# A change to a kernel

A Trainium2 kernel in Tile. Each change is traced through the code before it is run; then its result is given, and at the end why.

## The inputs

From the reference program:

~~~python
D_MODEL = 1024
BATCH = 1
SEQ = 1024
DEPTH = 2
ATTN_HEADS = 8
ATTN_HEAD_DIM = 64
ATTN_WIDTH = ATTN_HEADS * ATTN_HEAD_DIM
HGRN_HEADS = 4
HGRN_HEAD_DIM = 128
HGRN_WIDTH = HGRN_HEADS * HGRN_HEAD_DIM
MIX_WIDTH = ATTN_WIDTH + HGRN_WIDTH
IN_PROJ_WIDTH = 3 * ATTN_WIDTH + 4 * HGRN_WIDTH
DILATED_PATTERNS = ((128, 1), (512, 4), (2048, 16))
ROPE_THETA = 10000.0
HGRN_CHUNK = 16
MLP_HIDDEN = 4 * D_MODEL
NORM_EPS = 1e-6
MASK_VALUE = -1e30
kernel_name = 'hymba_hgrn2_dilated_swa_hybrid'
_drawn_inputs = setup_inputs
def setup_inputs(seed: int = 0) -> dict:
    key = jax.random.key(seed)
    ks = jax.random.split(key, 12)
    f32 = jnp.float32
    x = jax.random.normal(ks[0], (BATCH, SEQ, D_MODEL), f32)
    norm_mix = 1.0 + 0.02 * jax.random.normal(ks[1], (DEPTH, D_MODEL), f32)
    w_in = jax.random.normal(ks[2], (DEPTH, D_MODEL, IN_PROJ_WIDTH), f32) * D_MODEL ** -0.5
    attn_out_gain = 1.0 + 0.02 * jax.random.normal(ks[3], (DEPTH, ATTN_WIDTH), f32)
    hgrn_lb_logits = 0.1 * jax.random.normal(ks[4], (DEPTH, HGRN_WIDTH), f32)
    hgrn_out_gain = 1.0 + 0.02 * jax.random.normal(ks[5], (DEPTH, HGRN_HEAD_DIM), f32)
    w_out = jax.random.normal(ks[6], (DEPTH, MIX_WIDTH, D_MODEL), f32) * MIX_WIDTH ** -0.5
    norm_mlp = 1.0 + 0.02 * jax.random.normal(ks[7], (DEPTH, D_MODEL), f32)
    w_up = jax.random.normal(ks[8], (DEPTH, D_MODEL, MLP_HIDDEN), f32) * D_MODEL ** -0.5
    w_down = jax.random.normal(ks[9], (DEPTH, MLP_HIDDEN, D_MODEL), f32) * MLP_HIDDEN ** -0.5
    norm_final = 1.0 + 0.02 * jax.random.normal(ks[10], (D_MODEL,), f32)
    return {'x': x, 'norm_mix': norm_mix, 'w_in': w_in, 'attn_out_gain': attn_out_gain,
            'hgrn_lb_logits': hgrn_lb_logits, 'hgrn_out_gain': hgrn_out_gain,
            'w_out': w_out, 'norm_mlp': norm_mlp, 'w_up': w_up, 'w_down': w_down,
            'norm_final': norm_final}
def setup_inputs(seed=0):
    import zlib
    import numpy as np
    out = dict(_drawn_inputs(seed))
    spreads = {}
    factors = {'attn_out_gain': 40.347,
     'hgrn_lb_logits': 29.254,
     'hgrn_out_gain': 66.977,
     'norm_mlp': 9.142,
     'norm_final': 25.133}
    for name, (base, spread) in spreads.items():
        noise = np.random.default_rng([zlib.crc32(name.encode()), seed]).standard_normal(out[name].shape)
        drawn = base * np.exp(spread * noise) if base else spread * noise
        out[name] = __import__('jax').numpy.asarray(drawn.astype(out[name].dtype))
    for name, factor in factors.items():
        out[name] = (out[name] * factor).astype(out[name].dtype)
    return out
~~~

## The kernel

This version passes the check below. Parts that the changes do not touch are left out, as marked.

~~~python
import heapq
from contextlib import ExitStack
import numpy as np
import concourse.bass as bass
import concourse.tile as tile
from concourse import mybir
from concourse._compat import with_exitstack
F32 = mybir.dt.float32
F32R = mybir.dt.float32r
U32 = mybir.dt.uint32
AF = mybir.ActivationFunctionType
OP = mybir.AluOpType
D = 1024
S = 1024
L = 2
AH = 8
HH = 4
EPS = 1e-6
NEG = -1e30
KT = D // 128
NH = 2
W = 512
# ... lines 23 to 32 stand in the diff
        self.tile, self.writers, self.readers, self.left = None, [], [], 0
        self.first, self.last, self.taken = None, None, False
    def __getitem__(self, key):
        return self.tile[key]
    @property
    def t(self):
        return self.tile
class Op:
    def __init__(self, index, engines, writes, reads, emit, table, join):
        self.index, self.engines, self.emit, self.table = index, engines, emit, table
        self.bufs = list({id(b): b for b in writes + reads}.values())
        self.preds, self.succs, self.writes, self.fresh = set(), [], writes, []
        self.ready, self.start, self.on = 0.0, None, None
# ... lines 46 to 64 left out
class Program:
    LATENCY = {"PE": 210.0, "ACT": 130.0, "DVE": 130.0, "POOL": 130.0, "SP": 2000.0}
    TABLE = 1280.0
    def __init__(self):
        self.ops = []
    def op(self, eng, cost, writes, reads, emit, table=None, join=False):
        engines = eng if isinstance(eng, dict) else {eng: cost}
        self.ops.append(Op(len(self.ops), engines, list(writes), list(reads), emit, table, join))
    def order(self):
# ... lines 74 to 80 stand in the diff
            ahead.append(total)
            total += o.engines.get("PE", 0.0)
        held = {t: np.zeros(len(self.ops), np.int32) for t in free}
        for o in self.ops:
            for b in o.writes:
                if b.first == o.index:
                    held[b.tag][b.first:b.last + 1] += 1
        for t, h in held.items():
            if h.max() > free[t]:
                i = int(h.argmax())
                raise RuntimeError(f"program order itself needs {h.max()} of {t} at {[b.name for b in self.ops[i].bufs]}")
        oldest = 0
# ... lines 93 to 98 stand in the diff
        now, done, out = 0.0, 0, []
        while done < len(self.ops):
            while oldest < len(self.ops) and self.ops[oldest].start is not None:
                oldest += 1
            for e in ready:
                if busy[e] > now:
                    continue
                kept, pick, other = [], None, None
                while ready[e]:
                    item = heapq.heappop(ready[e])
                    o = item[1]
# ... lines 110 to 116 stand in the diff
                        if not b.taken:
                            need.setdefault(b.tag, []).append(b.first)
                    ok = True
                    for t, at in need.items():
                        h = held[t][oldest:max(at)]
# ... lines 122 to 128 stand in the diff
                            other = o
                        if now - o.ready < PATIENCE:
                            continue
                    pick = o
                    break
                if pick is None:
                    pick = other
                for item in kept:
                    if item[1] is not pick:
                        heapq.heappush(ready[e], item)
                if pick is None:
                    continue
                o = pick
                cost = o.engines[e]
                if e == "ACT" and o.table and o.table != table:
                    cost += self.TABLE
                    table = o.table
                o.start, o.on = now, e
                busy[e] = now + cost
                o.fresh = [b for b in o.writes if not b.taken]
                for b in o.fresh:
                    b.taken = True
                    free[b.tag] -= 1
                    held[b.tag][oldest:b.first] += 1
                out.append(o)
                seq += 1
                heapq.heappush(events, (now + cost, seq, "end", o))
# ... lines 156 to 158 left out
            now, _, kind, o = heapq.heappop(events)
            if kind == "end":
# ... lines 161 to 166 left out
                for s in o.succs:
                    lag = 0.0 if s.engines.keys() == {o.on} and o.on != "SP" else self.LATENCY[o.on]
                    s.ready = max(s.ready, now + lag)
                    s.waiting -= 1
                    if not s.waiting:
                        seq += 1
                        heapq.heappush(events, (max(now, s.ready), seq, "ready", s))
# ... lines 174 to 179 stand in the diff
    nc = tc.nc
    V, A, PE = nc.vector, nc.scalar, nc.tensor
    E = {"DVE": nc.vector, "ACT": nc.scalar, "POOL": nc.gpsimd}
    ctx.enter_context(tc.manual_schedule())
    const = ctx.enter_context(tc.tile_pool(name="const", bufs=1))
    sbuf = ctx.enter_context(tc.tile_pool(name="sbuf", bufs=1))
    psum = ctx.enter_context(tc.tile_pool(name="psum", bufs=1, space=bass.MemoryType.PSUM))
    dram = ctx.enter_context(tc.tile_pool(name="dram", bufs=1, space=bass.MemoryType.DRAM))
# ... lines 188 to 191 left out
    ident = const.tile([128, 128], F32, name="ident")
# ... lines 193 to 199 left out
    tpt = const.tile([128, 1024], F32, name="tpt")
# ... lines 201 to 204 left out
    V.memset(epst, EPS)
    def col(i):
        return colt[:, i:i + 1]
    C_MIX, C_MLP, C_FIN, C_ATT, C_HG, C_LB = 0, 16, 32, 40, 48, 50
    lg = colt[:, C_LB:C_LB + L * HH].rearrange("p (l h) -> p l h", l=L)
    lbw = const.tile([128, 8, HH], F32, name="lbw")
# ... lines 211 to 216 stand in the diff
    for l in range(L):
        V.tensor_mul(lbw[:, 1 + l], lbw[:, 3 + l], lbw[:, 6])
    V.tensor_add(lbw[:, 7], lbw[:, 1], lbw[:, 2])
    lbt = const.tile([128, 2, HH], F32, name="lbt")
    V.tensor_sub(lbt[:, 0], lbw[:, 7], lbw[:, 1])
    V.tensor_scalar(lbt[:, 1], lbt[:, 0], -1.0, 1.0, op0=OP.mult, op1=OP.add)
    prog = Program()
    op = prog.op
    def slot(name, dt=F32, shape=None):
        return Buf(name, "slot", shape or [128, W], dt)
    def bank(name, tag):
        return Buf(name, tag, [128, W], F32)
    def c_act(n):
        return 80.0 + 0.833 * n
    def c_tt(n):
        return 65.0 + 1.042 * n
    def c_ts(n):
        return 65.0 + 0.521 * n
    def c_pool(n):
        return 100.0 + 2.2 * n
    def tt(dst, a, b, kind, n=W, pool=False, extra=()):
        engines = {"DVE": c_tt(n)}
        if pool:
            engines["POOL"] = c_pool(n)
        op(engines, 0, [dst[0]], [x[0] for x in (a, b) if x[0] is not None] + list(extra),
           lambda e: E[e].tensor_tensor(dst[1](), a[1](), b[1](), op=kind))
    def whole(b):
        return b, lambda: b.t
    def act(dst, src, func, n=W, bias=0.0, scale=1.0, table=None):
        op("ACT", c_act(n), [dst], [src], lambda e: A.activation(dst.t, src.t, func, bias=bias, scale=scale), table)
    def split(hi, lo, src, n=W, pool=False, join=False):
        op("ACT", c_act(n), [hi[0]], [src[0]], lambda e: A.copy(hi[1](), src[1]()), join=join)
        engines = {"DVE": c_tt(n)}
        if pool:
            engines["POOL"] = c_pool(n)
        op(engines, 0, [lo[0]], [src[0], hi[0]],
           lambda e: E[e].tensor_tensor(lo[1](), src[1](), hi[1]().bitcast(F32), op=OP.subtract), join=join)
    def hilo(src, name, pool=False):
        hi, lo = slot(name + "h", F32R), slot(name + "l", F32R)
        split(whole(hi), whole(lo), whole(src), pool=pool)
        return hi, lo
    def load(dst, view, src, nbytes, src_buf=None, join=False):
# ... lines 259 to 273 stand in the diff
        n = len(acts)
        wh, wl = unit
        for k0 in range(0, n, 2):
            xs = [acts[k][hf] for k in range(k0, k0 + 2)]
            def emit(e, k0=k0, xs=xs):
                for j in range(2):
                    k = k0 + j
                    cs = slice(off(k), off(k) + 128)
                    xh, xl = xs[j]
                    PE.matmul(ps.t, lhsT=wh[:, cs], rhs=xh.t, start=k == 0, stop=False)
                    PE.matmul(ps.t, lhsT=wh[:, cs], rhs=xl.t, start=False, stop=False)
                    PE.matmul(ps.t, lhsT=wl[:, cs], rhs=xh.t, start=False, stop=k == n - 1)
# ... lines 286 to 290 left out
    def gemm_tok(ps, grp, acts, blk, j):
        hf, c = divmod(blk, 4)
        ts = slice(c * 128, (c + 1) * 128)
        for k0 in range(0, KT, 4):
            wh, wl = grp.unit(k0 // 4)
            xs = [acts[k][hf] for k in range(k0, k0 + 4)]
            def emit(e, k0=k0, xs=xs, wh=wh, wl=wl):
                o = ps[:, j * 256:(j + 1) * 256]
                for i in range(4):
                    cs = slice(i * 256, (i + 1) * 256)
                    xh, xl = xs[i][0][:, ts], xs[i][1][:, ts]
                    PE.matmul(o, lhsT=xh, rhs=wh[:, cs], start=k0 + i == 0, stop=False)
                    PE.matmul(o, lhsT=xl, rhs=wh[:, cs], start=False, stop=False)
                    PE.matmul(o, lhsT=xh, rhs=wl[:, cs], start=False, stop=k0 + i == KT - 1)
            op("PE", 12 * 108.0, [ps], [wh, wl] + [b for x in xs for b in x], emit)
    def rstd(srcs, n, name):
        acc = None
        for s in srcs:
            sq = slot(name + "sq")
            act(sq, s, AF.Square)
            if acc is None:
                acc = sq
            else:
                tt(whole(acc), whole(acc), whole(sq), OP.add)
        ps = bank(name + "ms", "tr")
        op("PE", 858.0, [ps], [acc], lambda e: PE.matmul(ps.t, lhsT=ones, rhs=acc.t, start=True, stop=True))
        r = slot(name + "rs")
        act(r, ps, AF.Ln, bias=epst, scale=1.0 / n, table="ln")
        act(r, r, AF.Exp, scale=-0.5, table="ln")
# ... lines 320 to 324 left out
    def norm_h(xs, gcol, name):
        hs = [[None] * NH for _ in range(KT)]
        for hf in range(NH):
            r = rstd([xs[k][hf] for k in range(KT)], D, f"{name}{hf}")
            for k in range(KT):
                t = slot(f"{name}t")
                stt(whole(t), whole(xs[k][hf]), col(gcol + k), whole(r))
                hs[k][hf] = hilo(t, f"{name}{k}_{hf}", pool=True)
# ... lines 333 to 352 stand in the diff
        if l:
            xsaved = [[None] * NH for _ in range(KT)]
            for k in range(KT):
                for hf in range(NH):
                    d, x = Buf(f"xd{k}_{hf}", "dram", [128, W], F32), xs[k][hf]
# ... lines 358 to 366 stand in the diff
                for hf in range(NH):
                    ps = bank("psf", "gemm")
                    gemm8(ps, grp[0], m, hf, hs)
                    f, k = slot("f"), slot("k")
                    act(f, ps, AF.Sigmoid, table="sig")
                    act(k, ps, AF.Sigmoid, scale=-1.0, table="sig")
                    if l:
                        op("DVE", 460.0, [f], [f], lambda e, f=f, h=h: V.tensor_scalar(
                            f.t, f.t, lbt[:, 1, h:h + 1], lbt[:, 0, h:h + 1], op0=OP.mult, op1=OP.add))
# ... lines 376 to 381 stand in the diff
                    gemm8(ps, grp[1], m, hf, hs)
                    q = slot("q")
# ... lines 384 to 389 stand in the diff
                for cc in range(2):
                    ps = bank("psv", "gemm")
                    for j in range(2):
                        gemm_tok(ps, grp[3], hs, hf * 4 + cc * 2 + j, j)
                    for m in range(2):
                        v = pr["v", m, hf]
# ... lines 396 to 401 stand in the diff
                    gemm8(ps, grp[2], m, hf, hs)
                    g = slot("gt")
# ... lines 404 to 410 stand in the diff
            def emit(e):
                for c in range(4):
                    cs = slice(c * 128, (c + 1) * 128)
                    if transpose:
                        PE.transpose(dst[:, cs], a(c, cs), ident)
                    else:
                        PE.matmul(dst[:, cs], lhsT=a(c, cs), rhs=b(c, cs), start=True, stop=True)
            op("PE", 4 * (109.0 if transpose else 218.0), [dst], reads, emit)
        def hgrn_rec(p, pr):
            for m in range(2):
                h = 2 * p + m
                last = None
                for hf in range(NH):
                    f, k, q, gt, v = (pr[n, m, hf] for n in "fkqgv")
                    at = slot("at")
# ... lines 426 to 434 left out
                    for i, b in enumerate(LEVELS):
# ... lines 436 to 442 left out
                        def half(x, s, b=b):
                            return lambda: x.t.rearrange("p (n s b) -> p n s b", s=2, b=b)[:, :, s, :]
                        def part(s, b=b, nb=nb, tv=tv):
                            return lambda: tv().rearrange("p (n s) -> p n s", s=2)[:, :, s:s + 1].to_broadcast([128, nb, b])
                        tt((q, half(q, 1)), (q, half(q, 1)), (tot, part(0)), OP.mult, 256)
                        tt((k, half(k, 0)), (k, half(k, 0)), (tot, part(1)), OP.mult, 256)
                        def nxt(s=used, n=nb, tots=tots):
                            return tots[:, s:s + n]
                        def pick(s, tv=tv):
                            return lambda: tv().rearrange("p (n s) -> p n s", s=2)[:, :, s]
# ... lines 453 to 458 stand in the diff
                    kot = slot("kot")
                    act(kot, pst, AF.Copy)
                    pkv = bank("pkv", "tr")
                    pair4(pkv, lambda c, cs, kot=kot: kot[:, cs], lambda c, cs, v=v: v[:, c, :], [kot, v])
                    st = slot("st")
                    first = last
                    if hf == 0:
                        last = Buf("last", "last", [128, 128], F32)
                    for c in range(3 + (hf == 0)):
                        dst = (lambda c=c, st=st: st[:, (c + 1) * 128:(c + 2) * 128]) if c < 3 else (lambda last=last: last.t)
                        src = (lambda c=c, st=st: st[:, c * 128:(c + 1) * 128]) if c else (first and (lambda first=first: first.t))
                        sb = st if c else first
                        db = st if c < 3 else last
                        def emit(e, dst=dst, src=src, c=c, pkv=pkv, tots=tots, decay=decay):
                            kv = pkv[:, c * 128:(c + 1) * 128]
                            if src is None:
                                V.tensor_copy(dst(), kv)
                            else:
                                V.scalar_tensor_tensor(dst(), src(), tots[:, decay + c:decay + c + 1], kv,
                                                       op0=OP.mult, op1=OP.add)
                        op("DVE", 260.0, [db], [pkv, tots] + ([sb] if sb else []), emit)
                    po = bank("po", "acc")
                    def emit(e, po=po, v=v, at=at, st=st, first=first, q=q):
                        for c in range(4):
                            cs = slice(c * 128, (c + 1) * 128)
                            sc = st[:, cs] if c else first and first.t
                            PE.matmul(po[:, cs], lhsT=v[:, c, :], rhs=at[:, cs], start=True, stop=sc is None)
                            if sc is not None:
                                PE.matmul(po[:, cs], lhsT=sc, rhs=q[:, cs], start=False, stop=True)
                    op("PE", 8 * 218.0, [po], [v, at, st, q] + ([first] if first else []), emit)
                    r = rstd([po], 128, "ho")
# ... lines 490 to 502 stand in the diff
                for j in range(2):
                    pa = bank("psa", "gemm")
                    gemm8(pa, grp[j], 0, hf, hs)
                    pb = bank("psb", "gemm")
                    gemm8(pb, grp[j], 1, hf, hs)
                    t1, t2, t3, t4 = slot("t1"), slot("t2"), slot("t3"), slot("t4")
                    tt(whole(t1), whole(pa), whole(cs_), OP.mult)
                    tt(whole(t3), whole(pa), whole(sn_), OP.mult)
                    tt(whole(t2), whole(pb), whole(sn_), OP.mult)
                    tt(whole(t4), whole(pb), whole(cs_), OP.mult)
                    tt(whole(t1), whole(t1), whole(t2), OP.subtract, pool=True)
                    tt(whole(t3), whole(t3), whole(t4), OP.add, pool=True)
                    if j == 0:
                        dh = dl = Buf(f"q{l}{u}{hf}", "dram", [4, 128, W], F32)
                        lo = 64
                    else:
                        dh = Buf(f"kh{l}{u}{hf}", "dram", [4, 64, W], F32)
                        dl = Buf(f"kl{l}{u}{hf}", "dram", [4, 64, W], F32)
                        lo = 0
                    for o, t in ((0, t1), (32, t3)):
                        th, tl = hilo(t, "rt", pool=True)
# ... lines 524 to 540 stand in the diff
                qst.append(t)
                kk = []
                for w_ in range(2):
                    t, d = slot("kst", F32R), qk_st[1, u, hf][w_]
                    for o in (0, 64):
# ... lines 546 to 661 stand in the diff
            for gi in range(2):
                grp = Group(g0 + G_IN + G_OUT + ch * 2 + gi, f"w{l}u{ch}{gi}")
                for m in range(2):
                    for hf in range(NH):
                        ps = bank("psu", "gemm")
# ... lines 667 to 672 left out
            for a, b in ([(hf, m) for hf in range(NH) for m in range(KT)] if ch == 7 else
# ... lines 674 to 676 left out
                tt(whole(xs[b][a]), whole(xs[b][a]), whole(ps), OP.add)
    for hf in range(NH):
        r = rstd([xs[k][hf] for k in range(KT)], D, "fin")
        for k in range(KT):
            x = xs[k][hf]
            y = slot("y")
# ... lines 683 to 689 stand in the diff
            tag = b.name if b.tag == "dram" else b.tag
# ... lines 691 to 698 stand in the diff
    inv = (np.float32(10000.0) ** (-np.arange(half, dtype=np.float32) / np.float32(half))).astype(np.float32)
    ang = np.arange(S, dtype=np.float32)[:, None] * inv[None, :]
    trig = np.stack([np.tile(np.cos(ang).T, (4, 1)), np.tile(np.sin(ang).T, (4, 1))]).astype(np.float32)
    d = 896 + np.arange(128)[:, None] - np.arange(1024)[None, :]
# ... lines 703 to 709 left out
    return trig, toep, lm, np.eye(128, dtype=np.float32)
def _lay_out(a):
    w_in, w_out, w_up, w_down = (a[n] for n in ("w_in", "w_out", "w_up", "w_down"))
    wts = np.empty((L * G_LAYER, 128, 2048), np.float32)
# ... lines 714 to 734 left out
        for part in range(2):
# ... lines 736 to 750 left out
def kernel(**inputs):
# ... lines 752 to 754 left out
    xT, wts, cols = _lay_out(a)
    trig, toep, lm, eye = _constants()
    nc = _bacc.Bacc("TRN2", target_bir_lowering=False, num_devices=1)
    arrays, args = {}, []
    for name, v in (("x", xT), ("wts", wts), ("cols", cols), ("trig", trig), ("toep", toep), ("lm", lm),
                    ("eye", eye)):
        arrays[f"in_{name}_dram"] = v
        args.append(nc.dram_tensor(f"in_{name}_dram", v.shape, mybir.dt.from_np(v.dtype), kind="ExternalInput").ap())
    args.append(nc.dram_tensor("out_0_dram", (D, S), F32, kind="ExternalOutput").ap())
# ... lines 764 to 767 left out
~~~

## The check

Each version is built for the chip and then run in the instruction-level simulator with its race detector on. The run must end, and the outputs must be finite and agree with the reference within bounds. A version can fail by a data race, a semaphore race, a deadlock, NaN or inf, wrong values, a read of memory that it has not written, or a refusal by the build. The simulator fills memory that was never written with NaN and refuses most reads of bytes that still belong to an earlier tile. Tile gives a tile its slot at its first write; tiles of one tag take their slots in the order in which the code first writes them, while other ready work may be reordered; a deadlock over slots is found when the kernel is built.

## Change 1, to the kernel above

~~~diff
--- before.py
+++ after.py
@@ -23,10 +23,18 @@
 G_IN, G_OUT, G_UP, G_DN = 14, 4, 16, 16
 G_LAYER = G_IN + G_OUT + G_UP + G_DN
 LEVELS = (1, 2, 4, 8, 16, 32, 64)
-COUNT = {"slot": 74, "raw": 2, "whi": 4, "wlo": 4, "mx": 6, "ls": 6, "last": 2, "gemm": 3, "sc": 2, "tr": 2, "acc": 1,
+COUNT = {"slot": 74, "raw": 3, "trig": 2, "whi": 4, "wlo": 4, "mx": 6, "ls": 6, "last": 2, "gemm": 3, "sc": 2, "tr": 2, "acc": 1,
          "dram": 1 << 20}
-LOOKAHEAD = 150e3
+LOOKAHEAD = {"PE": 60e3, "SP": 40e3}
 PATIENCE = 5e3
+TABLES = {"ln": "natural_log_exp_and_others", "sig": "sigmoid_and_others"}
+def weave(*parts):
+    live = [[0, *p] if isinstance(p, tuple) else [0, p, 1] for p in parts]
+    while live:
+        part = min(live, key=lambda p: p[0] / p[2])
+        part[0] += 1
+        if next(part[1], live) is live:
+            live.remove(part)
 class Buf:
     def __init__(self, name, tag, shape, dt):
         self.name, self.tag, self.shape, self.dt = name, tag, shape, dt
@@ -74,7 +82,7 @@
         free = dict(COUNT)
         busy = {e: 0.0 for e in self.LATENCY}
         ready = {e: [] for e in self.LATENCY}
-        table = None
+        table = "ln"
         events, seq = [], 0
         ahead, total = [], 0.0
         for o in self.ops:
@@ -93,6 +101,8 @@
         def arrive(o):
             for e in o.engines:
                 heapq.heappush(ready[e], (o.index, o))
+        def queue(e, index):
+            return sum(o.engines[e] for i, o in ready[e] if i < index and o.start is None)
         for o in self.ops:
             if not o.waiting:
                 arrive(o)
@@ -110,7 +120,7 @@
                     if o.start is not None:
                         continue
                     kept.append(item)
-                    if oldest < len(self.ops) and ahead[o.index] > ahead[oldest] + LOOKAHEAD:
+                    if oldest < len(self.ops) and ahead[o.index] > ahead[oldest] + LOOKAHEAD.get(e, 60e3):
                         break
                     need = {}
                     for b in o.writes:
@@ -122,7 +132,8 @@
                         ok = ok and free[t] >= len(at) and (not len(h) or h.max() + len(at) <= COUNT[t])
                     if not ok:
                         continue
-                    if any(f != e and max(now, busy[f]) + c < now + o.engines[e] for f, c in o.engines.items()):
+                    if any(f != e and max(now, busy[f]) + c + queue(f, o.index) < now + o.engines[e]
+                           for f, c in o.engines.items()):
                         continue
                     if e == "ACT" and o.table and o.table != table:
                         if other is None:
@@ -174,6 +185,7 @@
             elif kind == "ready":
                 arrive(o)
         self.length = now
+        print("planned", now / 1e3)
         return out
 @with_exitstack
 def trunk(ctx: ExitStack, tc: tile.TileContext, xT, wts, cols, trig, toep, lmask, ident_d, out):
@@ -211,6 +223,7 @@
     V.tensor_tensor(lbw[:, 0], lg[:, 0], lg[:, 1], op=OP.max)
     for l in range(L):
         V.tensor_sub(lbw[:, 1 + l], lg[:, l], lbw[:, 0])
+    A.preload_act_table_set(TABLES["ln"])
     A.activation(lbw[:, 3:5], lbw[:, 1:3], AF.Exp)
     V.tensor_add(lbw[:, 5], lbw[:, 3], lbw[:, 4])
     V.reciprocal(lbw[:, 6], lbw[:, 5])
@@ -259,15 +272,14 @@
         op("SP", nbytes / 360.0, [dst], [src_buf] if src_buf else [], lambda e: nc.sync.dma_start(view(), src()), join=join)
     class Group:
         def __init__(self, g, name, pool=False):
-            self.raw, self.g, self.name, self.u, self.pool = None, g, name, {}, pool
+            self.g, self.name, self.u, self.pool = g, name, {}, pool
         def unit(self, i):
-            if self.raw is None:
-                self.raw = Buf(self.name, "raw", [128, 2048], F32)
-                load(self.raw, lambda: self.raw.t, lambda: wts[self.g], 1 << 20)
             if i not in self.u:
+                raw = Buf(self.name, "raw", [128, 1024], F32)
+                load(raw, lambda: raw.t, lambda: wts[self.g][:, i * 1024:(i + 1) * 1024], 1 << 19)
                 hi = Buf(f"{self.name}h{i}", "whi", [128, 1024], F32R)
                 lo = Buf(f"{self.name}l{i}", "wlo", [128, 1024], F32R)
-                split(whole(hi), whole(lo), (self.raw, lambda: self.raw[:, i * 1024:(i + 1) * 1024]), 1024, self.pool)
+                split(whole(hi), whole(lo), whole(raw), 1024, self.pool)
                 self.u[i] = (hi, lo)
             return self.u[i]
     def gemm(ps, unit, off, acts, hf):
@@ -333,20 +345,19 @@
         return hs
     def rows(k, hf):
         return slice(k * 128, (k + 1) * 128), slice(hf * W, (hf + 1) * W)
-    def load_x(src):
-        xs = [[None] * NH for _ in range(KT)]
-        for hf in range(NH):
-            for k in range(KT):
-                x = slot(f"x{k}_{hf}")
-                i, j = rows(k, hf)
-                saved = src and src[k][hf]
-                if saved:
-                    load(x, lambda x=x: x.t, lambda saved=saved: saved.t, 1 << 18, saved)
-                else:
-                    load(x, lambda x=x: x.t, lambda i=i, j=j: xT[i, j], 1 << 18)
-                xs[k][hf] = x
-        return xs
-    xs, xsaved = load_x(None), None
+    def load_x(src, k, hf):
+        x = slot(f"x{k}_{hf}")
+        i, j = rows(k, hf)
+        saved = src and src[k][hf]
+        if saved:
+            load(x, lambda: x.t, lambda: saved.t, 1 << 18, saved)
+        else:
+            load(x, lambda: x.t, lambda: xT[i, j], 1 << 18)
+        return x
+    xs, xsaved = [[None] * NH for _ in range(KT)], None
+    for hf in range(NH):
+        for k in range(KT):
+            xs[k][hf] = load_x(None, k, hf)
     for l in range(L):
         g0 = l * G_LAYER
         hs = norm_h(xs, C_MIX + l * KT, f"n{l}")
@@ -358,9 +369,8 @@
                     load(d, lambda d=d: d.t, lambda x=x: x.t, 1 << 18, x)
                     xsaved[k][hf] = d
         mixed = [[None] * NH for _ in range(KT)]
-        qk_st, vraw = {}, {}
-        def hgrn_proj(p):
-            pr = {}
+        qk_st, vv = {}, {}
+        def hgrn_proj(p, pr):
             grp = [Group(g0 + 4 * p + j, f"w{l}h{p}{j}", True) for j in range(4)]
             for m in range(2):
                 h = 2 * p + m
@@ -376,6 +386,7 @@
                         op("DVE", 400.0, [k], [k], lambda e, k=k, h=h: V.tensor_scalar(
                             k.t, k.t, lbt[:, 1, h:h + 1], None, op0=OP.mult))
                     pr["f", m, hf], pr["k", m, hf] = f, k
+                    yield
             for m in range(2):
                 for hf in range(NH):
                     ps = bank("psq", "gemm")
@@ -384,6 +395,7 @@
                     act(q, ps, AF.Sigmoid, table="sig")
                     stt(whole(q), whole(ps), 128.0 ** -0.5, whole(q))
                     pr["q", m, hf] = q
+                    yield
             for hf in range(NH):
                 for m in range(2):
                     pr["v", m, hf] = slot("v", shape=[128, 4, 128])
@@ -396,6 +408,7 @@
                         op("ACT", c_act(256), [v], [ps], lambda e, v=v, ps=ps, m=m, cc=cc: A.copy(
                             v[:, cc * 2:cc * 2 + 2, :], ps.t.rearrange("p (j m c) -> p j m c", j=2, m=2)[:, :, m, :]),
                            join=True)
+                    yield
             for m in range(2):
                 for hf in range(NH):
                     ps = bank("psg", "gemm")
@@ -404,7 +417,7 @@
                     act(g, ps, AF.Sigmoid, table="sig")
                     tt(whole(g), whole(g), whole(ps), OP.mult)
                     pr["g", m, hf] = g
-            return pr
+                    yield
         hout = [[None] * NH for _ in range(HH)]
         c4 = "p (c t) -> p c t"
         def pair4(dst, a, b, reads, transpose=False):
@@ -453,6 +466,7 @@
                         tt((tots, nxt), (tot, pick(0)), (tot, pick(1)), OP.mult, nb)
                         tot, tv = tots, nxt
                         used += nb
+                        yield
                     decay = used - 4
                     pst = bank("pst", "tr")
                     pair4(pst, lambda c, cs, k=k: k[:, cs], None, [k], True)
@@ -490,13 +504,19 @@
                     t = slot("ho")
                     stt(whole(t), whole(po), col(C_HG + l), whole(r))
                     tt(whole(t), whole(t), whole(gt), OP.mult, pool=True)
-                    hout[h][hf] = t
+                    keep_ = []
+                    for y in hilo(t, "mh", pool=True):
+                        d = Buf(f"mh{l}_{h}_{hf}_{len(keep_)}", "dram", [128, W], F32)
+                        load(d, lambda d=d: d.t, lambda y=y: y.t.bitcast(F32), 1 << 18, y)
+                        keep_.append(d)
+                    hout[h][hf] = keep_
+                    yield
         def attn_proj(u):
             grp = [Group(g0 + 8 + 3 * u + j, f"w{l}a{u}{j}", True) for j in range(3)]
             for hf in range(NH):
                 trg = []
                 for i in range(2):
-                    t = slot("trig")
+                    t = Buf("trig", "trig", [128, W], F32)
                     load(t, lambda t=t: t.t, lambda i=i, hf=hf: trig[i][:, hf * W:(hf + 1) * W], 1 << 18)
                     trg.append(t)
                 cs_, sn_ = trg
@@ -524,17 +544,23 @@
                         load(dh, lambda dh=dh, o=o: dh[:, o:o + 32, :], lambda th=th: th.t.bitcast(F32), 1 << 18, th, True)
                         load(dl, lambda dl=dl, o=o + lo: dl[:, o:o + 32, :], lambda tl=tl: tl.t.bitcast(F32), 1 << 18, tl, True)
                     qk_st[j, u, hf] = dh, dl
+                    yield
+                    yield
             for b2 in range(4):
                 ps = bank("psva", "gemm")
                 for j in range(2):
                     gemm_tok(ps, grp[2], hs, b2 * 2 + j, j)
-                vr = slot("vr", shape=[128, 2, 256])
-                op("ACT", c_act(W), [vr], [ps], lambda e, vr=vr, ps=ps: A.copy(vr.t, ps.t.rearrange("p (j c) -> p j c", j=2)))
-                vraw[u, b2] = vr
+                for j in range(2):
+                    t = slot("vv", F32R, shape=[128, 4, 128])
+                    def src(ps=ps, j=j):
+                        return ps[:, j * 256:(j + 1) * 256].rearrange("p (h d) -> p h d", h=4)
+                    split((t, lambda t=t: t[:, :, 0:64]), (t, lambda t=t: t[:, :, 64:128]), (ps, src), 256)
+                    vv[u, 2 * b2 + j] = t
+                yield
         araw = [[None] * NH for _ in range(4)]
         def head_load(h):
             u, hq = divmod(h, 4)
-            qst, ks, vv = [], [], []
+            qst, ks = [], []
             for hf in range(NH):
                 t, d = slot("qst", F32R), qk_st[0, u, hf][0]
                 load(t, lambda t=t: t.t.bitcast(F32), lambda d=d: d[hq], 1 << 18, d)
@@ -546,116 +572,128 @@
                         load(t, lambda t=t, o=o: t[o:o + 64, :].bitcast(F32), lambda d=d: d[hq], 1 << 17, d, True)
                     kk.append(t)
                 ks.append(kk)
-            for hf in range(NH):
-                t = slot("vv", F32R, shape=[128, 4, 128])
-                for j in range(2):
-                    r = vraw[u, hf * 2 + j]
-                    split((t, lambda t=t, j=j: t[:, 2 * j:2 * j + 2, 0:64]), (t, lambda t=t, j=j: t[:, 2 * j:2 * j + 2, 64:128]),
-                          (r, lambda r=r: r[:, :, hq * 64:hq * 64 + 64]), 128, pool=True, join=True)
-                vv.append(t)
-            return qst, ks, vv
-        def scores(hd, hf):
-            qst, ks, _ = hd
-            mx = Buf("mx", "mx", [128, 2, 4], F32)
-            sp = {}
-            for i in range(4):
-                qb = hf * 4 + i
-                for c in range(hf + 1):
-                    n = min(W, (qb + 1) * 128 - c * W)
-                    ps, t = bank("sc", "sc"), slot("sp")
-                    def emit(e, ps=ps, n=n, i=i, c=c):
-                        lq = qst[hf][:, i * 128:(i + 1) * 128]
-                        PE.matmul(ps[:, :n], lhsT=lq, rhs=ks[c][0][:, :n], start=True, stop=False)
-                        PE.matmul(ps[:, :n], lhsT=lq, rhs=ks[c][1][:, :n], start=False, stop=True)
-                    op("PE", 2 * max(107.0, n / 2.4), [ps], [qst[hf]] + ks[c], emit)
-                    def emit(e, ps=ps, t=t, n=n, i=i, c=c, x0=c * W - 128 * qb + 896):
-                        V.tensor_tensor_reduce(t[:, :n], ps[:, :n], tpt[:, x0:x0 + n], 1.0, -3e38,
+            return qst, ks
+        def scores(hd, n):
+            qst, ks = hd
+            mx = Buf("mx", "mx", [128, 2, 2], F32)
+            sp, room = {}, None
+            for c in range(n // 2 + 1):
+                for i in range(2):
+                    qb = 2 * n + i
+                    w = min(W, (qb + 1) * 128 - c * W)
+                    if room is None or room[1] + w > W:
+                        room = [slot("sp"), 0]
+                    t, o = room
+                    room[1] += w
+                    ps = bank("sc", "sc")
+                    def emit(e, ps=ps, w=w, qb=qb, c=c):
+                        lq = qst[qb // 4][:, (qb % 4) * 128:(qb % 4 + 1) * 128]
+                        PE.matmul(ps[:, :w], lhsT=lq, rhs=ks[c][0][:, :w], start=True, stop=False)
+                        PE.matmul(ps[:, :w], lhsT=lq, rhs=ks[c][1][:, :w], start=False, stop=True)
+                    op("PE", 2 * max(107.0, w / 2.4), [ps], [qst[qb // 4]] + ks[c], emit)
+                    def emit(e, ps=ps, t=t, o=o, w=w, i=i, c=c, x0=c * W - 128 * qb + 896):
+                        V.tensor_tensor_reduce(t[:, o:o + w], ps[:, :w], tpt[:, x0:x0 + w], 1.0, -3e38,
                                                OP.add, OP.max, mx[:, c, i:i + 1])
-                    op("DVE", c_tt(n), [t, mx], [ps], emit, join=True)
-                    sp[i, c] = t, n
+                    op("DVE", c_tt(w), [t, mx], [ps], emit, join=True)
+                    sp[i, c] = t, o, w
             return mx, sp
-        def soft(hf, mx, sp):
-            ls = Buf("ls", "ls", [128, 2, 4], F32)
-            if hf:
+        def soft(n, mx, sp):
+            ls = Buf("ls", "ls", [128, 2, 2], F32)
+            two = n // 2
+            if two:
                 op("DVE", 70.0, [mx], [mx], lambda e: V.tensor_tensor(mx[:, 0], mx[:, 0], mx[:, 1], op=OP.max))
             op("DVE", 70.0, [mx], [mx], lambda e: V.tensor_scalar(mx[:, 0], mx[:, 0], -0.125, None, op0=OP.mult))
-            for (i, c), (t, n) in sp.items():
-                op("ACT", c_act(n) + 55, [t, ls], [t, mx], lambda e, t=t, n=n, i=i, c=c: A.activation(
-                    t[:, :n], t[:, :n], AF.Exp, bias=mx[:, 0, i:i + 1], scale=0.125, accum_out=ls[:, c, i:i + 1]), "ln", True)
-            if hf:
+            for (i, c), (t, o, w) in sp.items():
+                op("ACT", c_act(w) + 190, [t, ls], [t, mx], lambda e, t=t, o=o, w=w, i=i, c=c: A.activation(
+                    t[:, o:o + w], t[:, o:o + w], AF.Exp, bias=mx[:, 0, i:i + 1], scale=0.125,
+                    accum_out=ls[:, c, i:i + 1]), "ln", True)
+            if two:
                 op("DVE", 70.0, [ls], [ls], lambda e: V.tensor_add(ls[:, 0], ls[:, 0], ls[:, 1]))
             op("DVE", 90.0, [ls], [ls], lambda e: V.reciprocal(ls[:, 0], ls[:, 0]))
-            for (i, c), (t, n) in sp.items():
-                def emit(e, t=t, n=n, i=i):
+            for (i, c), (t, o, w) in sp.items():
+                def emit(e, t=t, o=o, w=w, i=i):
                     if e == "DVE":
-                        V.tensor_scalar(t[:, :n], t[:, :n], ls[:, 0, i:i + 1], None, op0=OP.mult)
+                        V.tensor_scalar(t[:, o:o + w], t[:, o:o + w], ls[:, 0, i:i + 1], None, op0=OP.mult)
                     else:
-                        A.activation(t[:, :n], t[:, :n], AF.Copy, scale=ls[:, 0, i:i + 1])
-                op({"DVE": c_ts(n), "ACT": c_act(n)}, 0, [t], [t, ls], emit)
-        def values(h, hd, hf, sp):
-            vv = hd[2]
+                        A.activation(t[:, o:o + w], t[:, o:o + w], AF.Copy, scale=ls[:, 0, i:i + 1])
+                op({"DVE": c_ts(w), "ACT": c_act(w)}, 0, [t], [t, ls], emit, join=True)
+        def values(h, n, sp):
+            u, hq = divmod(h, 4)
             po = bank("pv", "acc")
-            nkb = 4 * (hf + 1)
-            for kb in range(nkb):
-                c, kc = divmod(kb, 4)
-                i0 = max(0, kb - 4 * hf)
-                n = W - i0 * 128
+            for k2 in range(n + 1):
+                cols_ = 512 if k2 < n else 384
                 pt = bank("ptr", "tr")
-                def emit(e, pt=pt, i0=i0, c=c, kc=kc):
-                    for i in range(i0, 4):
-                        PE.transpose(pt[:, i * 128:(i + 1) * 128], sp[i, c][0][:, kc * 128:(kc + 1) * 128], ident)
-                op("PE", 109.0 * (4 - i0), [pt], [sp[i, c][0] for i in range(i0, 4)], emit)
+                todo = [(j, i) for j in range(2) for i in range(2) if k2 < n or i >= j]
+                def at(j, i, k2=k2):
+                    return j * 256 + (i - (j if k2 == n else 0)) * 128
+                def emit(e, pt=pt, k2=k2, todo=todo, at=at):
+                    for j, i in todo:
+                        c, kc = divmod(2 * k2 + j, 4)
+                        t, o, w = sp[i, c]
+                        PE.transpose(pt[:, at(j, i):at(j, i) + 128], t[:, o + kc * 128:o + kc * 128 + 128], ident)
+                op("PE", 109.0 * len(todo), [pt], [sp[i, (2 * k2 + j) // 4][0] for j, i in todo], emit)
                 ph, pl = slot("pth", F32R), slot("ptl", F32R)
-                cut = slice(i0 * 128, W)
-                split((ph, lambda ph=ph, cut=cut: ph[:, cut]), (pl, lambda pl=pl, cut=cut: pl[:, cut]),
-                      (pt, lambda pt=pt, cut=cut: pt[:, cut]), n)
-                def emit(e, ph=ph, pl=pl, cut=cut, c=c, kc=kc, kb=kb):
-                    lv = vv[c][:, kc, :]
-                    PE.matmul(po[:, cut], lhsT=lv, rhs=ph[:, cut], start=kb == 0, stop=False)
-                    PE.matmul(po[:, cut], lhsT=lv, rhs=pl[:, cut], start=False, stop=kb == nkb - 1)
-                op("PE", 2 * max(107.0, n / 2.4), [po], [vv[c], ph, pl], emit)
-            kt, o = h // 2, (h % 2) * 64
+                split((ph, lambda ph=ph, w=cols_: ph[:, :w]), (pl, lambda pl=pl, w=cols_: pl[:, :w]),
+                      (pt, lambda pt=pt, w=cols_: pt[:, :w]), cols_)
+                def emit(e, ph=ph, pl=pl, k2=k2, vs=(vv[u, 2 * k2], vv[u, 2 * k2 + 1])):
+                    for j in range(2):
+                        o = 128 if k2 == n and j else 0
+                        lv = vs[j][:, hq, :]
+                        cs = slice(j * 256, j * 256 + 256 - o)
+                        PE.matmul(po[:, o:256], lhsT=lv, rhs=ph[:, cs], start=k2 == 0 and j == 0, stop=False)
+                        PE.matmul(po[:, o:256], lhsT=lv, rhs=pl[:, cs], start=False, stop=k2 == n and j == 1)
+                op("PE", 4 * 108.0, [po], [vv[u, 2 * k2], vv[u, 2 * k2 + 1], ph, pl], emit)
+            kt, o, hf = h // 2, (h % 2) * 64, n // 2
             if araw[kt][hf] is None:
                 araw[kt][hf] = slot(f"ar{kt}_{hf}")
             ar, half = araw[kt][hf], slot("pvt")
-            op("ACT", c_act(W), [half], [po], lambda e: A.copy(half[0:64, :], po[64:128, :]))
-            op("DVE", c_tt(W), [ar], [po, half],
-               lambda e: V.tensor_tensor(ar[o:o + 64, :], po[0:64, :], half[0:64, :], op=OP.add))
+            cs = slice((n % 2) * 256, (n % 2) * 256 + 256)
+            op("ACT", c_act(256), [half], [po], lambda e: A.copy(half[0:64, :256], po[64:128, :256]))
+            op("DVE", c_tt(256), [ar], [po, half],
+               lambda e: V.tensor_tensor(ar[o:o + 64, cs], po[0:64, :256], half[0:64, :256], op=OP.add), join=True)
         def attention(heads):
             for h in heads:
                 hd = head_load(h)
-                for hf in range(NH):
-                    mx, sp = scores(hd, hf)
-                    soft(hf, mx, sp)
-                    values(h, hd, hf, sp)
+                for n in range(4):
+                    mx, sp = scores(hd, n)
+                    soft(n, mx, sp)
+                    values(h, n, sp)
+                    yield
         def out_part(part, xs):
             acts = mixed[4 * part:4 * part + 4]
             grp = [Group(g0 + G_IN + 2 * part + gi, f"w{l}o{part}{gi}", True) for gi in range(2)]
             for hf in range(NH):
+                if part:
+                    for h in range(HH):
+                        pair = []
+                        for d in hout[h][hf]:
+                            y = slot("mh", F32R)
+                            load(y, lambda y=y: y.t.bitcast(F32), lambda d=d: d.t, 1 << 18, d)
+                            pair.append(y)
+                        mixed[4 + h][hf] = pair
+                    acts = mixed[4:]
+                    yield
                 for m in range(KT):
+                    if part:
+                        xs[m][hf] = load_x(xsaved, m, hf)
                     ps = bank("pso", "gemm")
                     gemm4(ps, grp, m, hf, acts)
                     tt(whole(xs[m][hf]), whole(xs[m][hf]), whole(ps), OP.add)
-        p0 = hgrn_proj(0)
-        hgrn_rec(0, p0)
-        attn_proj(0)
-        attention(range(0, 4))
-        p1 = hgrn_proj(1)
-        hgrn_rec(1, p1)
-        attn_proj(1)
-        attention(range(4, 8))
-        for hf in range(NH):
-            for h in range(HH):
-                mixed[4 + h][hf] = hilo(hout[h][hf], f"mh{h}_{hf}", pool=True)
-        xs = load_x(xsaved)
-        out_part(1, xs)
+                    yield
+        pr = [{}, {}]
+        weave(hgrn_proj(0, pr[0]))
+        weave((hgrn_rec(0, pr[0]), 32), (hgrn_proj(1, pr[1]), 16))
+        weave((hgrn_rec(1, pr[1]), 32), (attn_proj(0), 12))
+        weave((attention(range(0, 4)), 16), (attn_proj(1), 12))
+        xs = [[None] * NH for _ in range(KT)]
+        weave((attention(range(4, 8)), 16), (out_part(1, xs), 18))
         for hf in range(NH):
             r = rstd([araw[k][hf] for k in range(4)], 512, "an")
             for k in range(4):
                 t = slot("ant")
                 stt(whole(t), whole(araw[k][hf]), col(C_ATT + l * 4 + k), whole(r))
                 mixed[k][hf] = hilo(t, f"ma{k}_{hf}", pool=True)
-        out_part(0, xs)
+        weave(out_part(0, xs))
         hs = norm_h(xs, C_MLP + l * KT, f"m{l}")
         for ch in range(8):
             acts = [[None] * NH for _ in range(4)]
@@ -683,7 +721,7 @@
             stt(whole(y), whole(x), col(C_FIN + k), whole(r))
             i, j = rows(k, hf)
             op("SP", 730.0, [], [y], lambda e, y=y, i=i, j=j: nc.sync.dma_start(out[i, j], y.t))
-    table = None
+    table = "ln"
     for o in prog.order():
         for b in o.fresh:
             bufs = None if b.tag == "dram" else COUNT[b.tag]
@@ -691,8 +729,7 @@
             b.tile = pools[b.tag].tile(b.shape, b.dt, name=b.name, tag=tag, bufs=bufs or 1)
         if o.on == "ACT" and o.table and o.table != table:
             table = o.table
-            if table == "ln":
-                A.preload_act_table_set("natural_log_exp_and_others")
+            A.preload_act_table_set(TABLES[table])
         o.emit(o.on)
 def _constants():
     half = 32
~~~

### Trace

1. Hunks in order.
- COUNT: `raw` 2→3, new tag `trig` 2; LOOKAHEAD becomes a dict per engine; TABLES and `weave` are added.
- Planner: initial table "ln", `queue`, a changed engine choice, a print.
- Start: `preload_act_table_set` before the first Exp.
- Group: `raw` becomes [128,1024], one per unit.
- `load_x` loads one tile; `hgrn_proj`, `hgrn_rec`, `attn_proj`, `attention` and `out_part` become generators.
- `hgrn_rec`: the hi/lo of `ho` is spilled to DRAM `mh...`. `attn_proj`: `trig` tag, and `vv` split straight from PSUM.
- Attention: 256-query blocks n=0..3, `mx`/`ls` [128,2,2], scores packed in slots, transposes packed in `tr` banks.
- `out_part(1)` reloads `mh` and x; the phases are woven; emission preloads each table.

2. Space. Before: raw 2 × 8192 B = 16384 B per partition. Now: raw 3 × 4096 + trig 2 × 2048 = 16384 B. `mx` and `ls` do not grow. PSUM stays 3+2+2+1 = 8 banks. The total does not grow. `pools` is built in left-out lines, so how "trig" gets its pool is not visible.

3. Does `weave` run every generator to its end? A tuple becomes `[0, gen, weight]`. A yield gives None, and `None is live` is false; exhaustion returns `live`, and the part is removed. Trips: `hgrn_rec` yields 4×(7+1)=32, `hgrn_proj` 4+4+4+4=16, `attn_proj` 2×4+4=12, `attention` 4×4=16, `out_part(1)` 2×(1+8)=18. These equal the weights. Each weave finishes before the next begins, so `pr[0]` is complete before `hgrn_rec(0)` and `vv[0,*]` before `attention(range(0, 4))`.

4. Group units. `raw` is local to the call; the load takes `wts[self.g][:, i * 1024:(i + 1) * 1024]` and `split(..., whole(raw), 1024, ...)` reads those same 1024 columns. Units 0 and 1 cover 0:1024 and 1024:2048. At most one weight user runs in each weave; `attn_proj` holds two groups, four units, over its hf loop, and `out_part` holds four. That fits `whi` 4 and `wlo` 4.

5. Is program order within 74 slots? `hs` is 16 pairs, 32 slots. In rec(0) with proj(1), `pr[0]` starts at 20; just before rec's first quarter ends, proj has made 8 (f and k). 32+20+8 = 60, plus `at`, `kot`, `st`, the rstd slots, `ho` and the mh pair: high sixties. Just before half: 32+15+12 = 59 plus the same. Over attention 0–3 with attn_proj(1), at most 32 + 16 `vv` + 4 `araw` + 2 `qst` + 4 `kst` + up to 4 `sp` + `pth`, `ptl`, `pvt` = 65. Some recurrence temporaries sit in left-out lines, so the first sum is an estimate with several slots of margin.

6. Score packing. n=0: w=128 at offset 0, then 256 at 128; total 384, one slot. n=1: 384, then 512 opens a new slot. n=2: c=0 gives 512 and 512; c=1 gives 128 and 256 sharing a third. n=3: 512, 512, 384, 512, four slots. Mask start `x0=c * W - 128 * qb + 896`: qb=0 gives 896+128=1024; qb=4, c=1 gives 896+128=1024; qb=7, c=1 gives 512+512=1024. All end inside `tpt`. For n<2 only `mx[:, 0]` and `ls[:, 0]` are read, and both columns are written by i=0 and 1; row 1 is read only under `two`, when c=1 has written it.

7. Can the shared score slot lose order through `join=True` on the scaling op? That op still lists `[t, ls]` as reads and exp lists `[t, mx]`, so each follows the writers recorded earlier for `t`; the two joined parts use disjoint `o:o + w`. The join rule itself is in left-out lines, but exp already used join while reading `t` in the passing version. Tile adds the semaphores for whatever order is emitted.

8. Transposes in `values`. k2<n: targets 0, 128, 256, 384, and `cols_` is 512. k2==n: (0,0)→0, (0,1)→128, (1,1)→256+(1-1)·128=256, so 0:384 is full and `cols_` 384 reads no unwritten column. The source block is at most the diagonal: n=3, k2=3, j=1, i=1 is kb=7, c=1, kc=3, columns 384:512 of w=512.

9. Value accumulation. The first matmul has `start=k2 == 0 and j == 0` over `po[:, 0:256]`; every later one adds. For n=0, j=1 adds `po[:, 128:256]` from columns 256:384, all covered by the opening write. The Trainium skill's PSUM page says first_mm clears the bits of the bank over the written quadrants and unflagged matmuls add where the bit is set. One group owns this `acc` bank, M=128, so no other group's start intervenes; no two acc users are woven together.

10. `vv`. `src` gives 256 PSUM columns as 4 heads × 64; hi goes to 0:64 and lo to 64:128 of each head, so `vs[j][:, hq, :]` is a full [128,128] lhsT. `split` has no pool flag: ACT and DVE read the PSUM, GpSimd does not. DVE has one PSUM input and one SBUF input. Legal.

11. `araw`. Head parity picks partitions 0:64 or 64:128, n%2 picks columns 0:256 or 256:512, n//2 picks hf. Two heads and four n fill both tiles before `rstd` reads them. `half[0:64, :256]` is written by ACT just before its read.

12. DRAM spill. `mh{l}_{h}_{hf}_{i}` is unique. The store reads `y`, the reload lists `d` as `src_buf`, so Tile orders the round trip; the skill's DMA page warns that a shared queue does not order it, and the tile dependency supplies the wait. `pair` is [hi, lo], as gemm unpacks. `mixed[4:]` shares its inner lists, and each hf is filled before `gemm4` reads it.

13. x. `xs[m][hf] = load_x(xsaved, m, hf)` precedes its add; layer 0 reads xT, layer 1 the saved tile. The lambdas capture locals of `load_x`, which each call makes anew and assigns once, so late binding does no harm here.

14. Could the planner stall? An op defers from e only when f would finish it strictly sooner; f sees the same lookahead (60e3 for ACT, DVE and POOL) and the opposite strict inequality cannot hold too. The oldest op never exceeds its own lookahead, SP's 40e3 included. Emission remains in planned start order, so slot releases belong to ops emitted earlier.

15. Tables. Both names occur in the skill's ScalarE table sets; Ln and Exp share the first, Sigmoid anchors the second, and fillers are in every set. The first Exp now runs under "ln", which matches both initial values.

16. Weighing. No hunk yields a fault. The riskiest new access is the packed read of `pt[:, :384]`, closed by `at` placing the diagonal block at 256. What remains is unseen: the pool for "trig", the exact slot peak and the join rule. The forecast is a pass.

Verdict before the run: it passes the check (chance of passing: 82 in 100).

### Result

The version passed the check.

## Why change 1 passed

A near version read memory that it had not written, or went out of bounds:

~~~text
RuntimeError: Attempt to read data for psum tensor ptr_3170 (id: 154) accessed memory that's potentially conflicting with
  - homs_2680 (line 712, id: 136)
~~~

From that version to this one (the hunks that bear on the fault; 18 others are left out):

~~~diff
--- before.py
+++ after.py
@@ -613,5 +625,5 @@
                 pt = bank("ptr", "tr")
                 todo = [(j, i) for j in range(2) for i in range(2) if k2 < n or i >= j]
-                def at(j, i):
+                def at(j, i, k2=k2):
                     return j * 256 + (i - (j if k2 == n else 0)) * 128
                 def emit(e, pt=pt, k2=k2, todo=todo, at=at):
~~~

The easiest place to break is the packed transpose in `values`. Its offsets come from `at`, which is called inside `emit`, and `emit` runs in the final `o.emit(o.on)` loop, after the `k2` loop has ended at `n`. The line that keeps it right is `def at(j, i, k2=k2):`, which fixes `k2` per trip.

The near version had `def at(j, i):`. By Python closure rules every call then saw `k2 == n`. For an off-diagonal trip with j=1, the targets become 128 (i=0) and 256 (i=1) instead of 256 and 384. Block (1,0) overwrites (0,1), and columns 384:512 get no write, while `cols_` is still 512 and `split` reads `pt[:, :512]`.

The message fits: a read of `ptr` meets bytes of `homs`, the `bank(name + "ms", "tr")` tile from `rstd([po], 128, "ho")`, which shares the two `tr` banks. Likely this is n=1, k2=0, the first off-diagonal trip; the message does not give the trip.

In the passing version the targets 0, 128, 256, 384 fill the bank when k2 < n, and 0, 128, 256 fill the 384 columns read when k2 == n. The deciding rules are Python's late binding, from the code, and the checker's refusal of bytes of an earlier tile, shown by the message.

On a chip. No chip run of this version is shown, and a pass in the simulator leaves that open.

The trace in hindsight. Step 8 decided it: its targets 0, 128, 256, 384 and 0, 128, 256 recount correctly. It took the intended `k2` for granted, though, and did not say that `at` runs at emission or that `k2=k2` binds it; step 13 discussed late binding only for `load_x`. Step 16 named the `pt[:, :384]` read as riskiest, while the near version's fault lies in the 512-column trips.

Steps 2, 5 and 7 rested partly on left-out lines (the pool for "trig", recurrence temporaries, the join rule), and step 5's sums were partial. The pass settles those three for this build and simulator run, though not the exact slot peak.

To carry over. When operations are recorded in a loop and emitted later, check that every helper called at emission binds its loop variable, including a helper that `emit` itself takes as a bound default, as `at=at` does here; then recount the columns written against the columns read with the values seen at emission.
